# A change to a kernel

A Trainium2 kernel in Tile for eight cores. Each change is traced through the code before it is run; then its result is given, and at the end why.

## The reference

~~~python
import jax, jax.numpy as jnp
from jax import lax
import numpy as np
D_MODEL = 1024
BATCH = 1
SEQ = 1024
DEPTH = 1
D_MIX = D_MODEL
ATTN_HEADS = 8
HEAD_DIM = 64
D_ATTN = ATTN_HEADS * HEAD_DIM
D_CONV = D_MIX - D_ATTN
CONV_GROUPS = 8
CONV_K = 31
DILATED_PATTERNS = ((128, 1), (512, 4), (2048, 16))
BLK = 128
D_FF = 2816
D_IN = 3 * D_ATTN + 2 * D_CONV
EPS = 1e-6
kernel_name = "hybrid_dilated_attn_conformer_conv_macaron"
def _rms(x, g):
    xf = x.astype(jnp.float32)
    y = xf * lax.rsqrt(jnp.mean(xf * xf, axis=-1, keepdims=True) + EPS)
    return (y * g.astype(jnp.float32)).astype(x.dtype)
def _layernorm(x, g, b):
    xf = x.astype(jnp.float32)
    mu = jnp.mean(xf, axis=-1, keepdims=True)
    var = jnp.mean(jnp.square(xf - mu), axis=-1, keepdims=True)
    y = (xf - mu) * lax.rsqrt(var + EPS)
    return (y * g.astype(jnp.float32) + b.astype(jnp.float32)).astype(x.dtype)
def _swiglu(x, w_gate, w_up, w_down):
    return (jax.nn.silu(x @ w_gate) * (x @ w_up)) @ w_down
def _banded_causal_attn(q, k, v, steps):
    Bp, L, H, Dh = q.shape
    N = L // BLK
    qb = q.reshape(Bp, N, BLK, H, Dh)
    kb = k.reshape(Bp, N, BLK, H, Dh)
    vb = v.reshape(Bp, N, BLK, H, Dh)
    def with_prev(a):
        prev = jnp.concatenate([jnp.zeros_like(a[:, :1]), a[:, :-1]], axis=1)
        return jnp.concatenate([prev, a], axis=2)
    kk, vv = with_prev(kb), with_prev(vb)
    s = jnp.einsum('bnqhd,bnkhd->bnhqk', qb, kk,
                   preferred_element_type=jnp.float32) * (Dh ** -0.5)
    qi = jnp.arange(BLK)[:, None]
    ci = jnp.arange(2 * BLK)[None, :]
    dist = BLK + qi - ci
    band = (dist >= 0) & (dist <= steps)
    first = (jnp.arange(N) == 0)[:, None, None] & (ci < BLK)[None]
    mask = band[None] & jnp.logical_not(first)
    s = jnp.where(mask[None, :, None], s, jnp.float32(-1e30))
    m = jnp.max(s, axis=-1, keepdims=True)
    p = jnp.exp(s - m)
    l = jnp.sum(p, axis=-1, keepdims=True)
    o = jnp.einsum('bnhqk,bnkhd->bnqhd', (p / l).astype(v.dtype), vv,
                   preferred_element_type=jnp.float32)
    lse = (m + jnp.log(l))[..., 0]
    return o.reshape(Bp, L, H, Dh), lse.transpose(0, 1, 3, 2).reshape(Bp, L, H)
def _dilated_causal_attn(q, k, v, window, dilation):
    B, S, H, Dh = q.shape
    span = dilation * BLK
    S_pad = -(-S // span) * span
    L = S_pad // dilation
    def strided(a):
        a = jnp.pad(a, ((0, 0), (0, S_pad - S), (0, 0), (0, 0)))
        return a.reshape(B, L, dilation, H, Dh).transpose(0, 2, 1, 3, 4).reshape(B * dilation, L, H, Dh)
    o, lse = _banded_causal_attn(strided(q), strided(k), strided(v), window // dilation)
    o = o.reshape(B, dilation, L, H, Dh).transpose(0, 2, 1, 3, 4).reshape(B, S_pad, H, Dh)[:, :S]
    lse = lse.reshape(B, dilation, L, H).transpose(0, 2, 1, 3).reshape(B, S_pad, H)[:, :S]
    return o, lse
def _conformer_conv(a, gate, conv_w, conv_b, ln_g, ln_b):
    glu = a * jax.nn.sigmoid(gate)
    y = lax.conv_general_dilated(
        glu, conv_w[:, None, :], window_strides=(1,), padding=[(CONV_K - 1, 0)],
        dimension_numbers=('NWC', 'WIO', 'NWC'), feature_group_count=D_CONV)
    y = y + conv_b
    return jax.nn.silu(_layernorm(y, ln_g, ln_b))
def setup_float32(seed: int = 0) -> dict:
    key = jax.random.key(0)
    ks = jax.random.split(key, 20)
    L = DEPTH
    def nrm(k, shape, scale):
        return jax.random.normal(k, shape, jnp.float32) * scale
    def gain(k, shape):
        return 1.0 + 0.02 * jax.random.normal(k, shape, jnp.float32)
    return {
        "x": jax.random.normal(ks[0], (BATCH, SEQ, D_MODEL), jnp.float32),
        "ffn1_norm": gain(ks[1], (L, D_MODEL)),
        "ffn1_w_gate": nrm(ks[2], (L, D_MODEL, D_FF), D_MODEL ** -0.5),
        "ffn1_w_up": nrm(ks[3], (L, D_MODEL, D_FF), D_MODEL ** -0.5),
        "ffn1_w_down": nrm(ks[4], (L, D_FF, D_MODEL), D_FF ** -0.5),
        "mix_norm": gain(ks[5], (L, D_MODEL)),
        "w_in": nrm(ks[6], (L, D_MODEL, D_IN), D_MODEL ** -0.5),
        "q_norm": gain(ks[7], (L, HEAD_DIM)),
        "k_norm": gain(ks[8], (L, HEAD_DIM)),
        "conv_w": nrm(ks[9], (L, CONV_K, D_CONV), CONV_K ** -0.5),
        "conv_b": nrm(ks[10], (L, D_CONV), 0.02),
        "conv_ln_g": gain(ks[11], (L, D_CONV)),
        "conv_ln_b": nrm(ks[12], (L, D_CONV), 0.02),
        "w_out": nrm(ks[13], (L, D_MIX, D_MODEL), D_MIX ** -0.5),
        "ffn2_norm": gain(ks[14], (L, D_MODEL)),
        "ffn2_w_gate": nrm(ks[15], (L, D_MODEL, D_FF), D_MODEL ** -0.5),
        "ffn2_w_up": nrm(ks[16], (L, D_MODEL, D_FF), D_MODEL ** -0.5),
        "ffn2_w_down": nrm(ks[17], (L, D_FF, D_MODEL), D_FF ** -0.5),
    }
def reference_float32(x, ffn1_norm, ffn1_w_gate, ffn1_w_up, ffn1_w_down, mix_norm, w_in, q_norm, k_norm,
              conv_w, conv_b, conv_ln_g, conv_ln_b, w_out, ffn2_norm, ffn2_w_gate, ffn2_w_up,
              ffn2_w_down):
    B, S, _ = x.shape
    h = x
    for l in range(DEPTH):
        h = h + 0.5 * _swiglu(_rms(h, ffn1_norm[l]), ffn1_w_gate[l], ffn1_w_up[l], ffn1_w_down[l])
        u = _rms(h, mix_norm[l]) @ w_in[l]
        q, k, v, ca, cg = jnp.split(
            u, np.cumsum([D_ATTN, D_ATTN, D_ATTN, D_CONV]).tolist(), axis=-1)
        q = _rms(q.reshape(B, S, ATTN_HEADS, HEAD_DIM), q_norm[l])
        k = _rms(k.reshape(B, S, ATTN_HEADS, HEAD_DIM), k_norm[l])
        v = v.reshape(B, S, ATTN_HEADS, HEAD_DIM)
        outs, lses = [], []
        for window, dilation in DILATED_PATTERNS:
            o, lse = _dilated_causal_attn(q, k, v, window, dilation)
            outs.append(o)
            lses.append(lse)
        wts = jax.nn.softmax(jnp.stack(lses, axis=0), axis=0)
        attn = jnp.sum(wts[..., None] * jnp.stack(outs, axis=0), axis=0)
        attn = attn.reshape(B, S, D_ATTN).astype(h.dtype)
        conv = _conformer_conv(ca, cg, conv_w[l], conv_b[l], conv_ln_g[l], conv_ln_b[l])
        h = h + jnp.concatenate([attn, conv], axis=-1) @ w_out[l]
        h = h + 0.5 * _swiglu(_rms(h, ffn2_norm[l]), ffn2_w_gate[l], ffn2_w_up[l], ffn2_w_down[l])
    return h
_drawn_inputs = setup_float32
def setup_float32(seed=0):
    import zlib
    import numpy as np
    out = dict(_drawn_inputs(seed))
    spreads = {}
    factors = {'ffn1_norm': 6.081,
     'mix_norm': 5.854,
     'q_norm': 8.0,
     'k_norm': 8.0,
     'conv_b': 29.312,
     'conv_ln_g': 47.432,
     'conv_ln_b': 56.912,
     'ffn2_norm': 7.826}
    for name, (base, spread) in spreads.items():
        noise = np.random.default_rng([zlib.crc32(name.encode()), seed]).standard_normal(out[name].shape)
        drawn = base * np.exp(spread * noise) if base else spread * noise
        out[name] = __import__('jax').numpy.asarray(drawn.astype(out[name].dtype))
    for name, factor in factors.items():
        out[name] = (out[name] * factor).astype(out[name].dtype)
    return out
def setup_inputs():
    return {k: jnp.asarray(v).astype(jnp.bfloat16) for k, v in setup_float32(0).items()}
def reference(**inputs):
    out = reference_float32(**{k: v.astype(jnp.float32) for k, v in inputs.items()})
    return jax.tree.map(lambda v: v.astype(jnp.bfloat16), out)
~~~

## The kernel

This version passes the check below. Parts that the changes do not touch are left out, as marked.

~~~python
import contextlib
import numpy as np
import ml_dtypes
import concourse.bass as bass
from concourse import mybir
from concourse.replica_groups import get_cc_xor_peer_info, get_hbm_peer
B16 = mybir.dt.bfloat16
F32 = mybir.dt.float32
I32 = mybir.dt.int32
ALU = mybir.AluOpType
ACT = mybir.ActivationFunctionType
AX = mybir.AxisListType
EPS = 1e-6
D = 1024
FF = 2816
FH = FF // 2
GROUPS = [list(range(8))]
PAIRS = ("core_a", "core_b")
ALL = ("core_a", "core_b", "hbm")
def input_shard_spec():
    return {
        "x": (None, PAIRS, None),
        "ffn1_w_gate": (None, None, "hbm"),
        "ffn1_w_up": (None, None, "hbm"),
        "ffn1_w_down": (None, "hbm", None),
        "ffn2_w_gate": (None, None, "hbm"),
        "ffn2_w_up": (None, None, "hbm"),
        "ffn2_w_down": (None, "hbm", None),
    }
def _mask_table():
    t = np.arange(1024)
    off = 7 - t // 128
    inner = t % 128
    p = np.arange(128)[:, None]
    d = 128 * off + p - inner
    c = ((d >= 0) & (d <= 128)).astype(np.int64)
    c += (d >= 0) & (d <= 512) & (d % 4 == 0)
    c += (d >= 0) & (d <= 2048) & (d % 16 == 0)
    return np.array([1e30, 0.0, -np.log(2.0), -np.log(3.0)])[c].astype(np.float32)
def kernel(tc, ins, outs):
# ... lines 41 to 45 left out
    ET = mybir.EngineType
    with contextlib.ExitStack() as st:
        cpool = st.enter_context(tc.sbuf_pool(name="consts", bufs=1))
        wpool = st.enter_context(tc.sbuf_pool(name="weights", bufs=18))
        apool = st.enter_context(tc.sbuf_pool(name="acts", bufs=1))
# ... lines 51 to 53 left out
        def mm_tile(nm):
            return psum.tile([128, 1024], F32, tag="mm", name=nm)
        def h_tile(nm):
            return psum.tile([128, 512], F32, tag="mm", name=nm)
        def f_tile(nm):
            return pst.tile([128, 512], F32, tag="tp", name=nm)
        def tp_tile(nm):
            return pst.tile([128, 1024], B16, tag="tp", name=nm)
        ident = cpool.tile([128, 128], B16, name="ident")
        vec1 = cpool.tile([8, 128], B16, name="vec1")
        nc.gpsimd.dma_start(out=vec1[:], in_=ins["ffn1_norm"][0, :].rearrange("(k p) -> k p", p=128))
        nc.gpsimd.memset(ident[:], 0.0)
        nc.gpsimd.affine_select(
            out=ident[:],
            in_=ident[:],
            compare_op=ALU.not_equal,
            fill=1.0,
            base=0,
            pattern=[[-1, 128]],
            channel_multiplier=1,
        )
        xin = ins["x"]
        xs = [apool.tile([128, D], B16, tag=f"s{i + 1}", name=f"x{i}") for i in range(2)]
        def load_x(engine, i, h):
            cs = slice(512 * h, 512 * h + 512)
            engine.dma_start(out=xs[i][:, cs], in_=xin[0, i * 128 : i * 128 + 128, cs])
        load_x(nc.sync, 0, 0)
        load_x(nc.scalar, 1, 0)
        load_x(nc.scalar, 0, 1)
        x_own = apool.tile([128, D], B16, tag="xo", name="x_own")
        par_pe = nc.tensor.snap(nc.tensor.partition_id() % 2)
        mhalf = cpool.tile([128, 2], F32, name="mhalf")
        nc.gpsimd.memset(mhalf[:], -0.5)
        vecs = cpool.tile([18, 128], B16, name="vecs")
        nc.gpsimd.memset(vecs[:], 0.0)
        for i, nm in ((0, "mix_norm"), (8, "ffn2_norm")):
            nc.gpsimd.dma_start(out=vecs[i : i + 8, :], in_=ins[nm][0, :].rearrange("(k p) -> k p", p=128))
        nc.gpsimd.dma_start(out=vecs[16:17, 0:64], in_=ins["q_norm"][:, :])
        nc.gpsimd.dma_start(out=vecs[17:18, 0:64], in_=ins["k_norm"][:, :])
        loads = {}
        def gate(label, inst):
            tc.add_manual_dep(
                loads[label].ins,
                inst.ins.name,
                mybir.DependencyInfo(mybir.DependencyClass.Sync, mybir.DependencyReason.DATA),
                reason="an exchange goes before this load",
            )
        def load_cols(name, c0, c1, ks, pieces=1, between=None):
            w, n = c1 - c0, ks.stop - ks.start
            t = wpool.tile([128, 2048], B16, tag="w", name="w")
            v = t[:, 0 : n * w].rearrange("p (k f) -> p k f", k=n)
            src = ins[name][0, :, :].rearrange("(k p) f -> p k f", p=128)
            for k in range(0, n, n // pieces):
                k1 = k + n // pieces
                if between and k:
                    between()
                load = nc.sync.dma_start(out=v[:, k:k1, :], in_=src[:, ks.start + k : ks.start + k1, c0:c1])
            loads[name, c0, ks.start] = load
            return v
        def load_rows(name, j0, j1):
            n = j1 - j0
            t = wpool.tile([128, 2048], B16, tag="w", name="w")
            v = t[:, 0 : n * D].rearrange("p (j f) -> p j f", j=n)
            src = ins[name][0, :, :].rearrange("(j p) f -> p j f", p=128)
            loads[name, j0] = nc.sync.dma_start(out=v, in_=src[:, j0:j1, :])
            return v
        ALLK, LO, HI = slice(0, 8), slice(0, 4), slice(4, 8)
        with tc.manual_schedule(engines={ET.SP}):
            f1_g, f1_u = [], []
            for a in range(0, FH, 256):
                b = min(a + 256, FH)
                if a == 0:
                    f1_g.append(load_cols("ffn1_w_gate", a, b, ALLK, 2, lambda: load_x(nc.sync, 1, 1)))
                    f1_u.append(load_cols("ffn1_w_up", a, b, ALLK, 2))
                else:
                    f1_g.append(load_cols("ffn1_w_gate", a, b, ALLK))
                    f1_u.append(load_cols("ffn1_w_up", a, b, ALLK))
            f1_d = [load_rows("ffn1_w_down", a, min(a + 2, 11)) for a in range(0, 11, 2)]
            pid = nc.sync.partition_id()
            par = nc.sync.snap(pid % 2)
            nc.sync.dma_start(out=x_own[:], in_=xin[0, bass.ds(par * 128, 128), :])
            win = {}
            for i, ks in ((0, LO), (1, LO), (0, HI), (1, HI), (3, LO), (3, HI), (4, LO), (4, HI), (2, LO), (2, HI)):
                win[i, ks.start] = load_cols("w_in", 512 * i, 512 * (i + 1), ks)
            mask = cpool.tile([128, 1024], F32, name="mask")
            loads["mask"] = nc.sync.dma_start(out=mask[:], in_=mask_d[:, :])
            convb = cpool.tile([1, 512], B16, name="convb")
            loads["convb"] = nc.sync.dma_start(out=convb[:], in_=ins["conv_b"][:, :])
            lng = cpool.tile([128, 512], B16, name="lng")
            nc.sync.dma_start(out=lng[:], in_=ins["conv_ln_g"][0, :].partition_broadcast(128))
            lnb = cpool.tile([128, 512], B16, name="lnb")
            nc.sync.dma_start(out=lnb[:], in_=ins["conv_ln_b"][0, :].partition_broadcast(128))
            wout = {j: load_rows("w_out", j, j + 2) for j in (4, 6, 0, 2)}
            f2_c = [(0, 512), (512, 1024), (1024, FH)]
            f2_w = {}
            for a, b in f2_c:
                for ks in (LO, HI):
                    for nm in ("gate", "up"):
                        f2_w[nm, a, ks.start] = load_cols("ffn2_w_" + nm, a, b, ks)
            f2_d = [load_rows("ffn2_w_down", a, min(a + 2, 11)) for a in range(0, 11, 2)]
        recv1 = apool.tile([128, D], B16, name="recv1")
        send1 = apool.tile([128, D], B16, tag="s1", name="send1")
        qk_send = apool.tile([128, 8, 128], B16, name="qk_send")
        qk_recv = apool.tile([128, 8, 128], B16, name="qk_recv")
        v_send = apool.tile([128, 8, 66], B16, name="v_send")
        v_recv = apool.tile([128, 8, 66], B16, name="v_recv")
        glu = apool.tile([128, 512], B16, name="glu")
        glu_prev = apool.tile([32, 512], B16, name="glu_prev")
        nc.gpsimd.memset(glu_prev[:], 0.0)
        o_send = apool.tile([128, 8, 64], B16, name="o_send")
        o_recv = apool.tile([128, 8, 64], B16, name="o_recv")
        h2x = apool.tile([128, D], B16, name="h2x")
        send2 = [apool.tile([128, 512], B16, name=f"send2_{i}") for i in range(2)]
        recv2 = [apool.tile([128, 512], B16, name=f"recv2_{i}") for i in range(2)]
        g_cols = [(256 * g, 256 * g + 256) for g in range(4)]
        NG = len(g_cols)
        gat = [apool.tile([128, 8, b - a], B16, name=f"gat{i}") for i, (a, b) in enumerate(g_cols)]
        G = apool.tile([128, 8, 160], B16, name="G")
        A2A = "R P S F -> S P R F"
        ones16 = cpool.tile([1, 128], B16, name="ones16")
        nc.vector.memset(ones16[:], 1.0)
        filler = cpool.tile([128, 512], B16, name="filler")
        nc.vector.memset(filler[:], 1.0)
        def keep_busy(n, tile=f_tile):
            ps = tile("ps_idle")
            for _ in range(n):
                nc.tensor.matmul(ps[:], filler[:, 0:128], filler[:], start=True, stop=True)
        gain1 = cpool.tile([128, 8], F32, name="gain1")
        gains = cpool.tile([128, 18], F32, name="gains")
        gqk = cpool.tile([64, 1], F32, name="gqk")
        cdiag = cpool.tile([128, 8, 16, 64], B16, name="cdiag")
        dummy = cpool.tile([128, 1], F32, name="dummy")
        def preload(func):
            nc.scalar.activation(dummy[:], mhalf[:, 0:1], func, scale=0.0)
        def evac_dve(dst, tp, g, ks):
            n = ks.stop - ks.start
            nc.vector.tensor_tensor(
                dst[:, ks, :],
                tp[:, ks.start * 128 : ks.stop * 128].rearrange("p (k t) -> p k t", t=128),
                g[:, ks].unsqueeze(2).broadcast_to([128, n, 128]),
                ALU.mult,
            )
        def evac_act(dst, tp, g, ks):
            for k in range(ks.start, ks.stop):
                nc.scalar.activation(dst[:, k, :], tp[:, k * 128 : (k + 1) * 128], ACT.Copy, scale=g[:, k : k + 1])
        def transposes(tp, src, ks):
            for k in range(ks.start, ks.stop):
                cs = slice(k * 128, (k + 1) * 128)
                nc.tensor.transpose(tp[:, cs], src[:, cs], ident[:])
        shared = [recv1, qk_recv, v_recv, glu_prev, o_recv, h2x] + recv2 + gat
        with tc.collective(
            replica_groups=GROUPS,
            shared_outs=[t[:] for t in shared],
            sems=9 + NG,
        ) as cc, tc.manual_schedule(engines={ET.PE, ET.DVE, ET.Activation}):
            s_pair, s_qk, s_v, s_glu, s_o, s_h2 = cc.sems[:6]
# ... lines 210 to 212 left out
            def to_peer(dst, src, sem):
                for arm in tc.SwitchCoreId([ET.Pool], n=128):
                    peer = get_hbm_peer(arm.pa)
                    cc.remote_dma(
                        dst,
                        src,
                        remote_sem=sem,
                        pid=peer.peer_pid,
                        routing_id=peer.peer_routing_id,
                        dma_engine_mask=peer.peer_dma_mask,
                    )
                cc.wait_inc(sem, 16, acquire=[dst])
# ... lines 225 to 240 left out
            def to_first(t, sem, last):
                for arm in tc.SwitchCoreId([ET.Pool], n=128):
                    r = arm.logical % 8
                    if r:
# ... lines 245 to 254 left out
                        if last:
                            cc.wait_inc(
                                s_sent,
                                NG * first.peer_dma_mask.bit_count(),
                                acquire_for_writing=[g[:, 0, :] for g in gat],
                                block_collective=True,
                            )
                    else:
                        masks = [get_cc_xor_peer_info(arm.logical + i, i).peer_dma_mask for i in range(1, 8)]
                        cc.wait_inc(sem, sum(m.bit_count() for m in masks), acquire=[t[:, 1:8, :]])
            keep_busy(4, h_tile)
            preload(ACT.Silu)
            xT = apool.tile([128, 8, 256], B16, tag="a4", name="xT")
            ssx = tpool.tile([128, 2], F32, tag="ss2", name="ssx")
            vx = tpool.tile([128, 2], F32, tag="vx", name="vx")
            rx = tpool.tile([128, 2], F32, tag="rx", name="rx")
            def x_half(h):
                ks = (LO, HI)[h]
                for i in range(2):
                    tp = tp_tile("tp_x")
                    transposes(tp, xs[i][:, ks.start * 128 : ks.stop * 128], LO)
                    if (h, i) == (0, 0):
                        tpv = tp_tile("tp_vec1")
                        nc.tensor.transpose(tpv[:, 0:8], vec1[:], ident[0:8, 0:8])
                        nc.vector.tensor_copy(gain1[:], tpv[:, 0:8])
                    evac = evac_act if (ks, i) == (HI, 0) else evac_dve
                    evac(xT[:, ks, 128 * i : 128 * i + 128], tp, gain1[:, ks], LO)
            x_half(0)
            keep_busy(1, h_tile)
            def x_squares():
                for i in range(2):
                    junk = tpool.tile([128, D], B16, tag="t2", bufs=4, name="junk")
                    nc.scalar.activation(junk[:], xs[i][:], ACT.Square, accum_out=ssx[:, i : i + 1])
                nc.gpsimd.tensor_scalar(vx[:], ssx[:], 1.0 / D, EPS, ALU.mult, ALU.add)
                nc.gpsimd.tensor_tensor(rx[:], vx[:], mhalf[:], ALU.pow)
            eye2 = cpool.tile([128, 64], B16, name="eye2")
            nc.gpsimd.dma_start(out=eye2[:], in_=eye2_d[:, :])
            cw_raw = cpool.tile([31, 512], B16, name="cw_raw")
            nc.gpsimd.dma_start(out=cw_raw[:], in_=ins["conv_w"][0, :, :])
            nc.gpsimd.memset(v_send[:], 1.0)
            nc.gpsimd.memset(G[64:128, :, 157:160], 0.0)
            diag = tpool.tile([128, 2, 256], B16, tag="dr", bufs=1, name="diag")
            R = apool.tile([128, 256], F32, name="R")
            def diagonal(dst, r, i):
                ts = slice(128 * i, 128 * i + 128)
                nc.vector.tensor_scalar(dst[:, 0, ts], ident[:], r[:, i : i + 1], None, ALU.mult)
                nc.vector.scalar_tensor_tensor(
                    dst[:, 1, ts], ident[:], r[:, i : i + 1], dst[:, 0, ts], ALU.mult, ALU.subtract
                )
            def spread(ps, d):
                for n in range(2):
                    nc.tensor.matmul(ps[:, 0:256], filler[:, 0:128], d[:, n, :], start=n == 0, stop=n == 1)
            def row_scales():
                for i in range(2):
                    diagonal(diag, rx, i)
                ps = h_tile("ps_r")
                spread(ps, diag)
                nc.vector.tensor_copy(R[:], ps[:, 0:256])
            def tables():
                tpv = psum.tile([128, 256], B16, tag="mm", name="tp_vecs")
                nc.tensor.transpose(tpv[:, 0:18], vecs[:], ident[0:18, 0:18])
                nc.vector.tensor_copy(gains[:], tpv[:, 0:18])
                nc.vector.tensor_scalar(gqk[:], gains[0:64, 16:17], gains[0:64, 17:18], -0.125, ALU.mult, ALU.mult)
            cwp = cpool.tile([128, 8, 16], B16, name="cwp")
            def conv_tables():
                nc.vector.memset(cwp[:], 0.0)
                tpw = psum.tile([128, 256], B16, tag="mm", name="tp_cw")
                for m in range(4):
                    nc.tensor.transpose(
                        tpw[:, 32 * m : 32 * m + 31], cw_raw[:, 128 * m : 128 * m + 128], ident[0:31, 0:31]
                    )
                taps = tpw[:, 0:128].rearrange("p (m i two) -> p m i two", m=4, two=2)
                pairs = cwp[:].rearrange("p (m g) i -> p m g i", g=2)
                for g in range(2):
                    ch = slice(64 * g, 64 * g + 64)
                    nc.vector.tensor_copy(pairs[0:64, :, g, :], taps[ch, :, :, 0])
                    nc.vector.tensor_copy(pairs[64:128, :, g, 0:15], taps[ch, :, 0:15, 1])
                for g in range(8):
                    nc.gpsimd.tensor_tensor(
                        cdiag[:, g, :, :],
                        eye2[:].unsqueeze(1).broadcast_to([128, 16, 64]),
# ... lines 336 to 338 left out
            hT = [apool.tile([128, 256], B16, name=f"hT{j}") for j in range(11)]
            def gate_up(js, between=None):
# ... lines 341 to 344 left out
                for g, j, ks in order:
# ... lines 346 to 352 left out
                    for k in range(ks.start, ks.stop):
                        nc.tensor.matmul(
                            out[j][:, g, :], wt[:, k, o : o + 128], xT[:, k, :], start=k == 0, stop=k == 7
                        )
                return out
            def swiglu(j, v):
                gr = tpool.tile([128, 256], F32, tag="gr", name="gr")
                nc.vector.tensor_tensor(gr[:], v[:, 0, :], R[:], ALU.mult)
                sg = tpool.tile([128, 256], B16, tag="sg", name="sg")
                nc.scalar.activation(sg[:], gr[:], ACT.Silu)
                ur = tpool.tile([128, 256], F32, tag="ur", name="ur")
                nc.vector.tensor_tensor(ur[:], v[:, 1, :], R[:], ALU.mult)
                nc.vector.tensor_tensor(hT[j][:], sg[:], ur[:], ALU.mult)
# ... lines 366 to 376 left out
            def down1(ps, i, h, js=range(11)):
                ts = bass.ds(par_pe * 128 if i else 128 - par_pe * 128, 128)
                for j in js:
                    nc.tensor.matmul(
                        ps[:],
                        hT[j][:, ts],
                        f1_d[j // 2][:, j % 2, h * 512 : (h + 1) * 512],
                        start=j == 0,
                        stop=j == 10,
                    )
            preload(ACT.Sqrt)
            psp = [h_tile(f"ps_dp{h}") for h in range(2)]
            for js in (range(0, 8), range(8, 11)):
                down1(psp[0], 0, 0, js)
                if 0 in js:
                    down1(psp[1], 0, 1, js)
            nc.scalar.activation(send1[:, 0:512], psp[0][:], ACT.Copy, scale=0.5)
            down1(psp[1], 0, 1, range(8, 11))
            gate(("w_in", 512, 4), nc.vector.tensor_scalar(send1[:, 512:1024], psp[1][:], 0.5, None, ALU.mult))
# ... lines 396 to 398 left out
            xr = apool.tile([128, D], F32, tag="a4", name="xr")
            h1 = apool.tile([128, D], B16, name="h1")
            ss2 = tpool.tile([128, 2], F32, tag="ss2", name="ss_h1")
            h1T = apool.tile([128, 8, 128], B16, tag="tt", name="h1T")
# ... lines 403 to 405 left out
            for h in range(2):
# ... lines 407 to 418 left out
                junk = tpool.tile([128, D], B16, tag="t2", bufs=4, name="junk")
                nc.scalar.activation(junk[:, cs], h1[:, cs], ACT.Square, accum_out=ss2[:, h : h + 1])
            v1 = apool.tile([128, 3], F32, name="v1")
            r1 = apool.tile([128, 2], F32, name="r1")
            nc.gpsimd.tensor_tensor(v1[:, 0:1], ss2[:, 0:1], ss2[:, 1:2], ALU.add)
            nc.gpsimd.tensor_scalar(v1[:, 1:2], v1[:, 0:1], 1.0 / D, EPS, ALU.mult, ALU.add)
            nc.gpsimd.tensor_tensor(r1[:, 0:1], v1[:, 1:2], mhalf[:, 0:1], ALU.pow)
            nc.gpsimd.tensor_scalar(r1[:, 1:2], r1[:, 0:1], 0.5, None, ALU.mult)
            nc.gpsimd.tensor_scalar(v1[:, 2:3], v1[:, 1:2], EPS, None, ALU.mult)
            def win_mm(dst, i, ks=ALLK, c0=0, c1=512):
                for k in range(ks.start, ks.stop):
                    nc.tensor.matmul(
                        dst, h1T[:, k, :], win[i, k // 4 * 4][:, k % 4, c0:c1], start=k == 0, stop=k == 7
                    )
            psq, psk0, psk1 = h_tile("ps_q"), h_tile("ps_k0"), f_tile("ps_k1")
            ssq = [apool.tile([128, n], F32, name=f"ssq{i}") for i, n in enumerate((8, 4, 4))]
            parts = [(0, psq[:], 0, 512), (1, psk0[:, 0:256], 0, 256), (1, psk1[:, 0:256], 256, 512)]
            def qk_mm(n, ks):
                i, src, c0, c1 = parts[n]
                win_mm(src, i, ks, c0, c1)
            def qk_squares(n):
                i, src, c0, c1 = parts[n]
                sq = tpool.tile([128, 512], F32, tag="f2", bufs=2, name="sq")
                nc.scalar.activation(sq[:, 0 : c1 - c0], src, ACT.Square)
                nc.vector.reduce_sum(ssq[n][:], sq[:, 0 : c1 - c0].rearrange("p (h d) -> p h d", d=64), AX.X)
            def qk_root(n):
                nc.scalar.activation(ssq[n][:], ssq[n][:], ACT.Sqrt, scale=1.0 / 64, bias=v1[:, 2:3])
                nc.vector.reciprocal(ssq[n][:], ssq[n][:])
            def qk_scale(n):
                i, src, c0, c1 = parts[n]
                return nc.vector.tensor_tensor(
                    qk_send[:, c0 // 64 : c1 // 64, 64 * i : 64 * i + 64],
                    src.rearrange("p (h d) -> p h d", d=64),
                    ssq[n][:].unsqueeze(2).broadcast_to([128, (c1 - c0) // 64, 64]),
                    ALU.mult,
                )
# ... lines 455 to 460 left out
                qk_mm(n, HI)
            qk_squares(0)
            qk_squares(1)
            qk_root(0)
            qk_scale(0)
            qk_root(1)
            qk_squares(2)
            qk_scale(1)
            qk_root(2)
            gate("mask", qk_scale(2))
            inc = cc.remote_dma_broadcast_einops(qk_recv[:], qk_send[:], remote_sem=s_qk, rearrange=A2A)
            cc.wait_inc(s_qk, inc, acquire=[qk_recv[:]])
            preload(ACT.Exp)
            psca, pscg = f_tile("ps_ca"), f_tile("ps_cg")
            win_mm(psca[:], 3)
            win_mm(pscg[:], 4)
            th = tpool.tile([128, 512], F32, tag="f2", bufs=2, name="th")
            ca = tpool.tile([128, 512], F32, tag="f2", bufs=2, name="ca")
            nc.scalar.activation(ca[:], psca[:], ACT.Copy, scale=r1[:, 1:2])
            nc.scalar.activation(th[:], pscg[:], ACT.Tanh, scale=r1[:, 1:2])
            gate("convb", nc.vector.scalar_tensor_tensor(glu[:], th[:], 1.0, ca[:], ALU.add, ALU.mult))
            to_next(glu_prev[:], glu[96:128, :], s_glu)
            Gv = G[:].rearrange("p (m g) t -> p m g t", g=2)
            def conv_transposes(src, n):
                tp = tp_tile("tp_g")
                for m in range(4):
                    nc.tensor.transpose(tp[:, n * m : n * m + n], src[:, 128 * m : 128 * m + 128], ident[0:n, 0:n])
                return tp[:, 0 : 4 * n].rearrange("p (m t) -> p m t", m=4)
            def conv_evac(tp, g, odd, i):
                ch, dst = slice(64 * g, 64 * g + 64), slice(64 * odd, 64 * odd + 64)
                c0 = 30 * i - odd * i
                n, t0 = (128, 0) if i else (32, 2 + odd)
                return Gv[dst, :, g, c0 : c0 + n - t0], tp[ch, :, t0:n]
            psv = f_tile("ps_v")
            win_mm(psv[:], 2, slice(0, 4))
            qT = apool.tile([64, 1024], B16, name="qT")
            kT = apool.tile([64, 1024], B16, name="kT")
            tps = []
            for b0, b1 in ((0, 6), (6, 8)):
                tp = tp_tile("tp_qk")
                for b in range(b0, b1):
                    nc.tensor.transpose(tp[:, (b - b0) * 128 : (b - b0 + 1) * 128], qk_recv[:, b, :], ident[:])
                tps.append(tp)
            nc.vector.tensor_copy(kT[:, 0:768], tps[0][64:128, 0:768])
            nc.scalar.activation(qT[:, 768:1024], tps[1][0:64, 0:256], ACT.Copy, scale=gqk[:])
            nc.vector.tensor_copy(kT[:, 768:1024], tps[1][64:128, 0:256])
            nc.scalar.activation(qT[:, 0:768], tps[0][0:64, 0:768], ACT.Copy, scale=gqk[:])
            win_mm(psv[:], 2, slice(4, 6))
            tpg = [conv_transposes(glu, 128) for g in range(2)]
            for odd in range(2):
                nc.scalar.activation(*conv_evac(tpg[0], 0, odd, 1), ACT.Copy)
                nc.vector.tensor_copy(*conv_evac(tpg[1], 1, odd, 1))
            win_mm(psv[:], 2, slice(6, 8))
            gate(
                ("w_out", 4),
                nc.scalar.activation(
                    v_send[:, :, 0:64], psv[:].rearrange("p (h d) -> p h d", d=64), ACT.Copy, scale=r1[:, 0:1]
                ),
            )
            inc = cc.remote_dma_broadcast_einops(v_recv[:], v_send[:], remote_sem=s_v, rearrange=A2A)
            cc.wait_inc(s_v, inc, acquire=[v_recv[:]])
            pcs = [f_tile("ps_conv")]
            conv_steps = iter([(g, i) for g in range(8) for i in (0, 8)])
            def conv_start():
                h = len(pcs) - 1
                c0, c1 = ((0, 384), (384, 512))[h]
                nc.tensor.matmul(pcs[h][:, 0 : c1 - c0], ones16[:], convb[:, c0:c1], start=True, stop=False)
            def conv_half():
                g, i0 = next(conv_steps)
                if (g, i0) == (6, 0):
                    pcs.append(f_tile("ps_conv2"))
                    conv_start()
                c0 = 64 * (g % 6)
                for i in range(i0, i0 + 8):
                    nc.tensor.matmul(
                        pcs[g // 6][:, c0 : c0 + 64],
                        G[:, g, 2 * i : 2 * i + 128],
                        cdiag[:, g, i, :],
                        start=False,
                        stop=(g, i) in ((5, 15), (7, 15)),
                    )
            mn = apool.tile([128, 8], F32, name="mn")
            def scores(qb):
                W = 128 * (qb + 1)
                ps = mm_tile("ps_s")
                for n0 in range(0, W, 512):
                    n1 = min(W, n0 + 512)
                    nc.tensor.matmul(ps[:, n0:n1], qT[:, qb * 128 : (qb + 1) * 128], kT[:, n0:n1], start=True, stop=True)
                pss[qb] = ps
            def add_mask(qb):
                W = 128 * (qb + 1)
                ps = pss[qb]
                sms[qb] = sm = tpool.tile([128, D], F32, tag="sm", bufs=3, name="sm")
                nc.vector.tensor_tensor_reduce(
                    sm[:, 0:W], ps[:, 0:W], mask[:, 1024 - W : 1024], 1.0, 3.0e38, ALU.add, ALU.min, mn[:, qb : qb + 1]
                )
            def weights(qb):
                W = 128 * (qb + 1)
                p[qb] = tpool.tile([128, D], B16, tag="t2", bufs=4, name="p")
                nc.scalar.activation(p[qb][:, 0:W], sms[qb][:, 0:W], ACT.Exp, scale=-1.0, bias=mn[:, qb : qb + 1])
            po, pts, flipped = {}, {}, {}
            def flip(*qbs):
                tp = tp_tile("tp_p")
                pt = tpool.tile([128, D], B16, tag="pt", bufs=3, name="pt")
                W = 0
                for qb in qbs:
                    pts[qb] = pt[:, W : W + 128 * (qb + 1)]
                    for kb in range(qb + 1):
                        nc.tensor.transpose(tp[:, W : W + 128], p[qb][:, 128 * kb : 128 * kb + 128], ident[:])
                        W += 128
                flipped[qbs[0]] = pt, tp, W
            def evac_p(qb):
                pt, tp, W = flipped[qb]
                nc.vector.tensor_copy(pt[:, 0:W], tp[:, 0:W])
            def evac_p_act(qb):
                pt, tp, W = flipped[qb]
                nc.scalar.activation(pt[:, 0:W], tp[:, 0:W], ACT.Copy)
            def values(qb):
                h, pt = qb // 4, pts[qb]
                if h not in po:
                    po[h] = pst.tile([128, 4, 65], F32, tag="tp", name="ps_o")
                for kb in range(qb + 1):
                    nc.tensor.matmul(
                        po[h][:, qb % 4, :],
                        pt[:, kb * 128 : (kb + 1) * 128],
                        v_recv[:, kb, 0:65],
                        start=kb == 0,
                        stop=kb == qb,
                    )
            def normalise(h):
                rl = tpool.tile([128, 4], F32, tag="rl", name="rl")
                nc.vector.reciprocal(rl[:], po[h][:, :, 64])
                return nc.vector.tensor_tensor(
                    o_send[:, 4 * h : 4 * h + 4, :],
                    po[h][:, :, 0:64],
                    rl[:].unsqueeze(2).broadcast_to([128, 4, 64]),
                    ALU.mult,
                )
            z = tpool.tile([128, 512], F32, tag="f2", bufs=2, name="z")
            stats = tpool.tile([128, 12], F32, tag="stats", name="stats")
            def conv_stats(h):
                nc.vector.bn_stats(stats[:, 6 * h : 6 * h + 6], pcs[h][:, 0 : 384 - 256 * h])
            def layernorm():
                mv = tpool.tile([128, 2], F32, tag="mv", name="mv")
                nc.vector.bn_aggr(mv[:], stats[:])
                vl = tpool.tile([128, 2], F32, tag="vl", name="vl")
                nc.gpsimd.tensor_scalar(vl[:, 0:1], mv[:, 1:2], EPS, None, ALU.add)
                nc.gpsimd.tensor_tensor(vl[:, 1:2], vl[:, 0:1], mhalf[:, 0:1], ALU.pow)
                return mv, vl
            def centre(h):
                cs = (slice(0, 384), slice(384, 512))[h]
                nc.vector.scalar_tensor_tensor(
                    z[:, cs], pcs[h][:, 0 : cs.stop - cs.start], mv[:, 0:1], lng[:, cs], ALU.subtract, ALU.mult
                )
            def affine(vl, cs):
                nc.vector.scalar_tensor_tensor(z[:, cs], z[:, cs], vl[:, 1:2], lnb[:, cs], ALU.mult, ALU.add)
            p, sms, pss = {}, {}, {}
            def conv_prev():
                tpg.append(conv_transposes(glu_prev, 32))
            def conv_prev_evac(g):
                for odd in range(2):
                    nc.scalar.activation(*conv_evac(tpg[2], g, odd, 0), ACT.Copy)
            steps = {
                "b": conv_start,
# ... lines 625 to 636 left out
            def run(program):
                for step in program.split():
                    done = steps[step[0]](*map(int, step[1:]))
                return done
# ... lines 641 to 651 left out
            cat = apool.tile([128, 8, 128], B16, name="cat")
            of = o_recv[:].rearrange("p s f -> p (s f)")
            for i in range(2):
                tp = tp_tile("tp_o")
                transposes(tp, of[:, 256 * i : 256 * i + 256], slice(0, 2))
                src = tp[:, 0:256].rearrange("p (k t) -> p k t", k=2)
                nc.scalar.activation(cat[:, 2 * i : 2 * i + 2, :], src, ACT.Copy)
            mv, vl = layernorm()
            for i in range(2):
                centre(i)
            zc = tpool.tile([128, 512], B16, tag="zc", bufs=1, name="zc")
# ... lines 663 to 667 left out
            def wout_mm(h, ks):
                cs = slice(h * 512, (h + 1) * 512)
                for k in ks:
                    nc.tensor.matmul(psw[h][:], cat[:, k, :], wout[k // 2 * 2][:, k % 2, cs], start=k == 0, stop=k == 7)
            wout_mm(0, (0, 1, 2, 3))
            for i in range(2):
# ... lines 674 to 677 left out
                if i:
                    nc.scalar.activation(cat[:, 6:8, :], src, ACT.Copy)
                else:
                    nc.vector.tensor_copy(cat[:, 4:6, :], src)
            wout_mm(0, (4, 5, 6, 7))
            h2 = apool.tile([128, D], B16, tag="s2", name="h2")
            ss2 = tpool.tile([128, 2], F32, tag="ss2", name="ss_h2")
            h2T = apool.tile([128, 8, 256], B16, tag="a4", name="h2T")
            h2T_of = [h2T[:, :, 128 * i : 128 * i + 128] for i in range(2)]
            v2 = apool.tile([128, 4], F32, name="v2")
            r2 = apool.tile([128, 2], F32, name="r2")
            def residual2(c0, c1):
                cs = slice(c0, c1)
                c = c0 // 512 * 512
                return nc.vector.tensor_tensor(h2[:, cs], psw[c0 // 512][:, c0 - c : c1 - c], h1[:, cs], ALU.add)
            def own_tokens(i):
                tp = tp_tile("tp_h2")
                k = 2 * i
                transposes(tp, h2[:, k * 128 : k * 128 + 256], slice(0, 2))
                evac = evac_dve if i % 2 else evac_act
                evac(h2T_of[1][:, k : k + 2, :], tp, gains[:, 8 + k : 10 + k], slice(0, 2))
# ... lines 699 to 707 left out
            for h in range(2):
                cs = slice(h * 512, (h + 1) * 512)
                junk = tpool.tile([128, D], B16, tag="t2", bufs=4, name="junk")
                nc.scalar.activation(junk[:, cs], h2[:, cs], ACT.Square, accum_out=ss2[:, h : h + 1])
            nc.gpsimd.tensor_tensor(v2[:, 0:1], ss2[:, 0:1], ss2[:, 1:2], ALU.add)
            nc.gpsimd.tensor_scalar(v2[:, 1:2], v2[:, 0:1], 1.0 / D, EPS, ALU.mult, ALU.add)
            nc.gpsimd.tensor_tensor(r2[:, 1:2], v2[:, 1:2], mhalf[:, 0:1], ALU.pow)
            h2h = apool.tile([128, 11, 256], B16, tag="hid", name="h2h")
            def gate_up2(c, i, between=None):
                a, b = f2_c[c]
                ps = mm_tile("ps_f2")
                for ks in (LO, HI):
                    for o, nm in ((0, "gate"), (512, "up")):
                        for k in range(ks.start, ks.stop):
                            nc.tensor.matmul(
                                ps[:, o : o + b - a],
                                h2T_of[i][:, k, :],
# ... lines 725 to 731 left out
            def partner_tokens():
                for h in range(2):
                    tp = tp_tile("tp_h2x")
                    transposes(tp, h2x[:, 512 * h : 512 * h + 512], LO)
                    ks = (LO, HI)[h]
                    if h == 0:
                        evac_act(h2T_of[0][:, ks, :], tp, gains[:, 8:12], LO)
                    else:
                        evac_dve(h2T_of[0][:, ks, :], tp, gains[:, 12:16], LO)
            def swiglu2(c, i, ps):
                w = f2_c[c][1] - f2_c[c][0]
                sg = tpool.tile([128, 512], B16, tag="gr", name="sg2")
                nc.scalar.activation(sg[:, 0:w], ps[:, 0:w], ACT.Silu, scale=r2[:, i : i + 1])
                hh = tpool.tile([128, 512], B16, tag="ur", name="hh")
                nc.vector.scalar_tensor_tensor(
                    hh[:, 0:w], ps[:, 512 : 512 + w], r2[:, i : i + 1], sg[:, 0:w], ALU.mult, ALU.mult
                )
                return hh
            def to_hidden(c, i, hh):
                a, b = f2_c[c]
                tph = tp_tile("tp_h")
                transposes(tph, hh, slice(0, (b - a) // 128))
                src = tph[:, 0 : b - a].rearrange("p (k t) -> p k t", t=128)
                dst = h2h[:, a // 128 : b // 128, 128 * i : 128 * i + 128]
                if i:
                    nc.scalar.activation(dst, src, ACT.Copy)
                else:
                    nc.vector.tensor_copy(dst, src)
            R2 = apool.tile([128, 256], F32, tag="R", name="R2")
            def spread_scales2():
                ps = f_tile("ps_r2")
                spread(ps, diag)
                nc.scalar.activation(R2[:], ps[:, 0:256], ACT.Copy)
            def gate_up_block(j, v, ts=slice(0, 256)):
                c = min(j // 4, 2)
                a = f2_c[c][0]
                o = 128 * j - a
                for g, nm in enumerate(("gate", "up")):
                    for k in range(8):
                        nc.tensor.matmul(
                            v[:, g, ts],
                            f2_w[nm, a, k // 4 * 4][:, k % 4, o : o + 128],
# ... lines 774 to 777 left out
            def swiglu_block(j, v, ts=slice(0, 256)):
                gr = tpool.tile([128, 256], F32, tag="gr", name="gr")
                nc.vector.tensor_tensor(gr[:, ts], v[:, 0, ts], R2[:, ts], ALU.mult)
                sg = tpool.tile([128, 256], B16, tag="sg", name="sg")
                nc.scalar.activation(sg[:, ts], gr[:, ts], ACT.Silu)
                ur = tpool.tile([128, 256], F32, tag="ur", name="ur")
                nc.vector.tensor_tensor(ur[:, ts], v[:, 1, ts], R2[:, ts], ALU.mult)
                nc.vector.tensor_tensor(h2h[:, j, ts], sg[:, ts], ur[:, ts], ALU.mult)
            diag = tpool.tile([128, 2, 256], B16, tag="dr", bufs=1, name="diag")
            ps = gate_up2(0, 1, (lambda: (own_tokens(2), own_tokens(3)), partner_tokens))
            hh_own = swiglu2(0, 1, ps)
            junk = tpool.tile([128, D], B16, tag="t2", bufs=4, name="junk")
            nc.scalar.activation(junk[:], h2x[:], ACT.Square, accum_out=v2[:, 2:3])
            nc.gpsimd.tensor_scalar(v2[:, 3:4], v2[:, 2:3], 1.0 / D, EPS, ALU.mult, ALU.add)
            nc.gpsimd.tensor_tensor(r2[:, 0:1], v2[:, 3:4], mhalf[:, 0:1], ALU.pow)
            ps = mm_tile("ps_gu2")
            v = [ps[:, 512 * n : 512 * n + 512] for n in range(2)] + [None] * 9
            partner = slice(0, 128)
            for j in range(11):
# ... lines 797 to 812 left out
                if j == 3:
                    swiglu_block(3, v[3], partner)
            def down2(dst, i, c0, c1, js=range(11)):
                for j in js:
                    nc.tensor.matmul(
                        dst,
                        h2h[:, j, i * 128 : (i + 1) * 128],
                        f2_d[j // 2][:, j % 2, c0:c1],
                        start=j == 0,
                        stop=j == 10,
                    )
            def partner_half(h):
                ps = f_tile("ps_p2")
                cs = (h * 512, h * 512 + 512)
                down2(ps[:], 0, *cs)
                nc.scalar.activation(send2[h][:], ps[:], ACT.Copy, scale=0.5)
                to_peer(recv2[h][:], send2[h][:], s_r2[h])
            xr2 = [apool.tile([128, 512], F32, tag=("xo", "tt")[i], name=f"xr2_{i}") for i in range(2)]
            rows = out[0, :, :].rearrange("(r p) f -> p r f", p=128)
            partner_half(0)
            for g, (a, b) in enumerate(g_cols):
# ... lines 834 to 841 left out
                with tc.If(pid == 0):
                    nc.sync.dma_start(out=rows[:, :, cs], in_=gat[g][:])
                if g == 0:
                    partner_half(1)
~~~

## The check

Each version is built for the chip and then run in the instruction-level simulator with its race detector on. The run must end, and the outputs must be finite and agree with the reference within bounds. A version can fail by a data race, a semaphore race, a deadlock, NaN or inf, wrong values, a read of memory that it has not written, or a refusal by the build. The simulator fills memory that was never written with NaN and refuses most reads of bytes that still belong to an earlier tile. Tile gives a tile its slot at its first write; tiles of one tag take their slots in the order in which the code first writes them, while other ready work may be reordered; a deadlock over slots is found when the kernel is built. The race detector takes semaphore waits and drains, with what follows from them, as order. Queue order serves between TensorE's matmuls and transposes, except in the row-tile case below; on another engine it does not order a compute instruction's write after an earlier compute instruction's read, whatever the distance. It also counts as data races, when nothing orders them, two engines on one PSUM bank and 32-partition quadrant, reads included; two matmuls from different row tiles of one tiling mode into one bank and quadrant; and two Pool instructions in which different Q7 cores both read or both write the same 16 partitions, the cores being counted from each operand's start partition. A wait on an engine's compute instruction covers its earlier compute instructions. Most reads of SBUF or PSUM bytes last written under another tensor's name are refused, padding included.

## Change 1, to the kernel above

~~~diff
--- before.py
+++ after.py
@@ -90,6 +90,9 @@
             nc.gpsimd.dma_start(out=vecs[i : i + 8, :], in_=ins[nm][0, :].rearrange("(k p) -> k p", p=128))
         nc.gpsimd.dma_start(out=vecs[16:17, 0:64], in_=ins["q_norm"][:, :])
         nc.gpsimd.dma_start(out=vecs[17:18, 0:64], in_=ins["k_norm"][:, :])
+        convb = cpool.tile([128, 512], B16, name="convb")
+        qT = apool.tile([128, 1024], B16, name="qT")
+        kT = apool.tile([128, 1024], B16, name="kT")
         loads = {}
         def gate(label, inst):
             tc.add_manual_dep(
@@ -137,8 +140,7 @@
                 win[i, ks.start] = load_cols("w_in", 512 * i, 512 * (i + 1), ks)
             mask = cpool.tile([128, 1024], F32, name="mask")
             loads["mask"] = nc.sync.dma_start(out=mask[:], in_=mask_d[:, :])
-            convb = cpool.tile([1, 512], B16, name="convb")
-            loads["convb"] = nc.sync.dma_start(out=convb[:], in_=ins["conv_b"][:, :])
+            loads["convb"] = nc.sync.dma_start(out=convb[0:1, :], in_=ins["conv_b"][:, :])
             lng = cpool.tile([128, 512], B16, name="lng")
             nc.sync.dma_start(out=lng[:], in_=ins["conv_ln_g"][0, :].partition_broadcast(128))
             lnb = cpool.tile([128, 512], B16, name="lnb")
@@ -170,8 +172,6 @@
         gat = [apool.tile([128, 8, b - a], B16, name=f"gat{i}") for i, (a, b) in enumerate(g_cols)]
         G = apool.tile([128, 8, 160], B16, name="G")
         A2A = "R P S F -> S P R F"
-        ones16 = cpool.tile([1, 128], B16, name="ones16")
-        nc.vector.memset(ones16[:], 1.0)
         filler = cpool.tile([128, 512], B16, name="filler")
         nc.vector.memset(filler[:], 1.0)
         def keep_busy(n, tile=f_tile):
@@ -292,6 +292,9 @@
             cw_raw = cpool.tile([31, 512], B16, name="cw_raw")
             nc.gpsimd.dma_start(out=cw_raw[:], in_=ins["conv_w"][0, :, :])
             nc.gpsimd.memset(v_send[:], 1.0)
+            nc.gpsimd.memset(convb[:], 0.0)
+            nc.gpsimd.memset(qT[64:128, :], 0.0)
+            nc.gpsimd.memset(kT[64:128, :], 0.0)
             nc.gpsimd.memset(G[64:128, :, 157:160], 0.0)
             diag = tpool.tile([128, 2, 256], B16, tag="dr", bufs=1, name="diag")
             R = apool.tile([128, 256], F32, name="R")
@@ -493,18 +496,16 @@
                 return Gv[dst, :, g, c0 : c0 + n - t0], tp[ch, :, t0:n]
             psv = f_tile("ps_v")
             win_mm(psv[:], 2, slice(0, 4))
-            qT = apool.tile([64, 1024], B16, name="qT")
-            kT = apool.tile([64, 1024], B16, name="kT")
             tps = []
             for b0, b1 in ((0, 6), (6, 8)):
                 tp = tp_tile("tp_qk")
                 for b in range(b0, b1):
                     nc.tensor.transpose(tp[:, (b - b0) * 128 : (b - b0 + 1) * 128], qk_recv[:, b, :], ident[:])
                 tps.append(tp)
-            nc.vector.tensor_copy(kT[:, 0:768], tps[0][64:128, 0:768])
-            nc.scalar.activation(qT[:, 768:1024], tps[1][0:64, 0:256], ACT.Copy, scale=gqk[:])
-            nc.vector.tensor_copy(kT[:, 768:1024], tps[1][64:128, 0:256])
-            nc.scalar.activation(qT[:, 0:768], tps[0][0:64, 0:768], ACT.Copy, scale=gqk[:])
+            nc.vector.tensor_copy(kT[0:64, 0:768], tps[0][64:128, 0:768])
+            nc.scalar.activation(qT[0:64, 768:1024], tps[1][0:64, 0:256], ACT.Copy, scale=gqk[:])
+            nc.vector.tensor_copy(kT[0:64, 768:1024], tps[1][64:128, 0:256])
+            nc.scalar.activation(qT[0:64, 0:768], tps[0][0:64, 0:768], ACT.Copy, scale=gqk[:])
             win_mm(psv[:], 2, slice(4, 6))
             tpg = [conv_transposes(glu, 128) for g in range(2)]
             for odd in range(2):
@@ -524,7 +525,7 @@
             def conv_start():
                 h = len(pcs) - 1
                 c0, c1 = ((0, 384), (384, 512))[h]
-                nc.tensor.matmul(pcs[h][:, 0 : c1 - c0], ones16[:], convb[:, c0:c1], start=True, stop=False)
+                nc.tensor.matmul(pcs[h][:, 0 : c1 - c0], filler[:, 0:128], convb[:, c0:c1], start=True, stop=False)
             def conv_half():
                 g, i0 = next(conv_steps)
                 if (g, i0) == (6, 0):
~~~

### Trace

1. Hunks in order.
 a. `convb` becomes `[128, 512]` B16 and its `tile()` call moves up; `qT` and `kT` become `[128, 1024]` B16 and move up too.
 b. The SP load now writes `convb[0:1, :]`; its label `loads["convb"]` stays.
 c. `ones16` and its DVE memset go.
 d. Three Pool memsets are added after `nc.gpsimd.memset(v_send[:], 1.0)`: all of `convb`, then rows 64..127 of `qT` and of `kT`.
 e. The old `qT`/`kT` tiles go; their four evacuations now name rows 0:64.
 f. `conv_start` multiplies `filler[:, 0:128]` by `convb[:, c0:c1]`, a contraction over 128 rows where it was over 1.

2. Space. A tile's bytes are reserved per partition whatever its row count, so `convb` stays at 1024 bytes and `qT`, `kT` at 2048 each. `ones16` frees its slot. Each moved tile has its own name and no shared tag in the printed lines, so no slot is contended. Growth is none; closed.

3. `qT` and `kT`. Writers: Pool zeros rows 64..127; ACT writes `qT[0:64, 768:1024]` and `qT[0:64, 0:768]`; DVE writes `kT[0:64, 0:768]` and `kT[0:64, 768:1024]`. Together all 128 rows and 1024 columns are written under these names. Reader: `scores`, with `qT[:, qb * 128 : (qb + 1) * 128]` and `kT[:, n0:n1]`. At qb=0 this is columns 0..127 of each; at qb=4, W=640, pieces 0..512 and 512..640; at qb=7, W=1024, two pieces of 512. Is the sum changed by 128 rows? Rows 64..127 add 0·0, and both sides are zeroed, so no NaN enters. The output columns and banks are as before.

4. Does `gqk` still fit? It is `[64, 1]` and scales inputs `tps[..][0:64, ...]` into `qT[0:64, ...]`: 64 rows on each. The DVE copies take PSUM rows 64..127 to SBUF rows 0..63, 64 on each side. Legal and the same movement as before; the memsets touch disjoint rows. Closed.

5. Could two Pool memsets count as different Q7 cores on one range? `convb[:]` starts at partition 0 and `qT[64:128]` at 64, so cores differ for partitions 64..79, and such a pair counts when nothing orders it, though the bytes belong to different tiles. No common bytes are written twice by these memsets.

6. `conv_start` operands. `filler` is `[128, 512]`, set to 1.0 by DVE just after the `ones16` site. `filler[:, 0:128]` against `convb[:, 0:384]` gives [128, 384]; for h=1, `convb[:, 384:512]` gives [128, 128] in `pcs[1]`. The result at each token is the column sum of `convb` over 128 rows. It equals conv_b only if row 0 holds conv_b and rows 1..127 hold 0.

7. So, what does row 0 hold when `conv_start` runs? In code order the writers of `convb` are:
 - first, in the SP block, `loads["convb"] = nc.sync.dma_start(out=convb[0:1, :], in_=ins["conv_b"][:, :])`;
 - later, after `x_half(0)`, `nc.gpsimd.memset(convb[:], 0.0)`.
 The memset covers rows 0..127, row 0 included. The moved `tile()` call writes nothing, so it does not put the clear ahead of the load. Dependencies are taken from the access history in code order: the memset overwrites bytes that the load wrote, so it waits for the load. The order is load, then clear. The later reader in `conv_start` waits for the clear. Row 0 is therefore zero at the matmul, and the group starts from a sum of 0 in place of conv_b.

8. Does the forced order make a cycle? `gate("convb", nc.vector.scalar_tensor_tensor(glu[:], ...))` makes the load wait for the `glu` write, by its stated reason "an exchange goes before this load". The `glu` write needs `th` and `ca`, scaled by `r1[:, 1:2]`, which Pool computes after the memset in code order; `rx`, from `x_squares` on Pool, is upstream too. If Pool held code order, the memset would wait for the load, the load for `glu`, and `glu` for Pool work behind the memset: a hang.

9. Does Pool hold code order? The manual schedules name `ET.SP` and then `ET.PE, ET.DVE, ET.Activation`; Pool is in neither. Its ready work may be reordered, so the `r1` and `rx` instructions, which have no data dependence on `convb`, can be placed ahead of the unready memset. The edges memset → load → `glu` → `r1` contain no edge back to the memset. A topological order exists: `r1`, `glu`, load, memset, `conv_start`. The exchanges in `to_peer` and `to_next` are Pool switch blocks taken as units; the body of `to_next` is left out. Whether a switch block holds back earlier unready Pool work is not shown, so the hang stays a possibility and not the main finding.

10. Does the same question touch the other two memsets? `qT` and `kT` have no earlier writer, so those memsets are ready at once and nothing upstream depends on a late event. Closed by `qT[64:128, :]` being their first write.

11. Race between the clear and its neighbours? Load and clear share bytes, and Tile places a wait between them; clear and matmul likewise. Removing `ones16` leaves no reader of it: its only printed use was in `conv_start`, now replaced.

12. Is a lost bias visible? conv_b is drawn at 0.02 and multiplied by 29.312, a spread near 0.59 per channel. The convolution output has a spread of a few units, since `mix_norm` is scaled by 5.854 and the taps sum to unit power; the earliest tokens, with few taps in range, are smaller still. The bias differs per channel, so the layernorm does not remove it, and `conv_ln_g` at about 47 then enlarges the difference before `w_out` and the residual. An error of order ten percent in the conv half is far above bf16 rounding. Everything remains finite.

13. Weighing. Certain from the printed lines: the whole-tile clear comes after the load in code order and wipes row 0, so the conv bias vanishes. Possible only if Pool cannot move other work past the waiting memset: a deadlock through `gate("convb", ...)`, which would then be met first. The unlisted Pool order points to the former. The forecast is finite but wrong output.

Verdict before the run: it gives wrong values (chance of passing: 3 in 100).

### Result

The version gave wrong values.

~~~text
AssertionError: relative error 1.581101e-01 > 2e-2
assert 0.15811009762724013 < 0.02
~~~

## Trying a fix

Step 7 found this fault: the clear of `convb` follows `loads["convb"]` in code order, so row 0 is zero in `conv_start`. The missing bias fits the relative error 0.15811 against the bound 0.02. The repair must put the clear before the load.

~~~diff
--- before.py
+++ after.py
@@ -92,4 +92,5 @@
         nc.gpsimd.dma_start(out=vecs[17:18, 0:64], in_=ins["k_norm"][:, :])
         convb = cpool.tile([128, 512], B16, name="convb")
+        nc.gpsimd.memset(convb[:], 0.0)
         qT = apool.tile([128, 1024], B16, name="qT")
         kT = apool.tile([128, 1024], B16, name="kT")
@@ -293,5 +294,4 @@
             nc.gpsimd.dma_start(out=cw_raw[:], in_=ins["conv_w"][0, :, :])
             nc.gpsimd.memset(v_send[:], 1.0)
-            nc.gpsimd.memset(convb[:], 0.0)
             nc.gpsimd.memset(qT[64:128, :], 0.0)
             nc.gpsimd.memset(kT[64:128, :], 0.0)
~~~

The clear becomes the first write of `convb` and depends on nothing, and the SP load then waits for it and fills row 0. Rows 1..127 stay zero, so `filler` yields exactly conv_b. The edge from the gated load back to a Pool memset disappears, and no space is added. The other two memsets already precede their evacuations and touch other rows. A second hidden numeric fault, in the padded scores, is the small risk left. Chance of passing: 95 in 100.

The patched version passed the check.

The pass confirms that with the clear first, row 0 keeps `conv_b` and the zero rows of `convb`, `qT` and `kT` do no harm; the patched version was not run on a chip. It cures the fault. The only added order is that the load now waits for an early Pool clear that depends on no load. Nothing of the change is given up, and the code shows no other place to mend.

## Why change 1 failed

Overlapping accesses to one tile keep code order where one of them writes; this comes from Tile's dependency tracking over the access history. Before the change the load was the only writer of the one-row `convb`, so nothing could clear what it brought. A chip would be harmed too, since semaphores order the clear after the load and the wrong sum follows from plain arithmetic.

The trace in hindsight. Step 7 decided it: "The order is load, then clear".

Step 5 closes on "No common bytes are written twice by these memsets"; that holds for `qT`, `kT` and `convb`, but the rule on Q7 cores goes by partitions, not by tiles or bytes, so it does not settle the question of step 5.

Step 8's possible hang did not occur: the failing version was built and its run ended with values, so the Pool work that `glu` needs did not stand behind the waiting memset, as step 9 argued. Step 9 left open whether a switch block holds back earlier Pool work, and the definition of `to_next` is not printed.

Step 12's "order ten percent" is an estimate for the conv half, while the message measures the whole output, so the two agree only in order of size. Its "few units" for the convolution output was not computed either.

To carry over. When an operand is widened and padded with zeros, check that the clear of the whole tile stands in code order before the write of the real rows, not merely before the reader.
